# A change to a kernel

A Trainium2 kernel in Tile. Each change is traced through the code before it is run; then its result is given, and at the end why.

## The inputs

From the reference program:

~~~python
D_MODEL = 1024
BATCH = 1
SEQ = 1024
DEPTH = 1
DEC_BATCH = 1
DEC_SEQ = 32
PAST_LEN = 1024
CHUNK = 64
D_MIX = D_MODEL
D_CONV = D_MIX // 2
CONV_WIDTH = 31
CONV_BUF = CONV_WIDTH - 1
D_HGRN = D_MIX - D_CONV
HGRN_HEADS = 4
HGRN_DK = D_HGRN // HGRN_HEADS
HGRN_DV = D_HGRN // HGRN_HEADS
D_IN = 2 * D_CONV + 4 * D_HGRN
SPLITS = (D_CONV, 2 * D_CONV, 2 * D_CONV + D_HGRN, 2 * D_CONV + 2 * D_HGRN, 2 * D_CONV + 3 * D_HGRN)
N_MEM = 256
MEM_HEADS = 4
MEM_HEAD_DIM = D_MODEL // MEM_HEADS
D_FF = 2816
EPS = 1e-6
kernel_name = 'hymba_conformer_hgrn2_streaming_step'
_first_inputs = setup_inputs
~~~

The reference program's inputs, by name, type and shape:

~~~text
x_prompt: float32 [1, 1024, 1024]
x_sample: float32 [1, 32, 1024]
mem_prompt: float32 [1, 256, 1024]
state_conv: float32 [1, 1, 30, 512]
state_hgrn: float32 [1, 1, 4, 128, 128]
cache_mem_k: float32 [1, 1, 256, 4, 256]
cache_mem_v: float32 [1, 1, 256, 4, 256]
ffn1_norm: float32 [1, 1024]
ffn1_w_gate: float32 [1, 1024, 2816]
ffn1_w_up: float32 [1, 1024, 2816]
ffn1_w_down: float32 [1, 2816, 1024]
mix_norm: float32 [1, 1024]
w_in: float32 [1, 1024, 3072]
conv_dw: float32 [1, 31, 512]
conv_dw_b: float32 [1, 512]
conv_ln_g: float32 [1, 512]
conv_ln_b: float32 [1, 512]
hgrn_lb: float32 [2, 512]
hgrn_norm: float32 [1, 4, 128]
w_out: float32 [1, 1024, 1024]
mem_norm: float32 [1, 1024]
mem_wk: float32 [1, 1024, 1024]
mem_wv: float32 [1, 1024, 1024]
xattn_norm: float32 [1, 1024]
xattn_wq: float32 [1, 1024, 1024]
xattn_wo: float32 [1, 1024, 1024]
ffn2_norm: float32 [1, 1024]
ffn2_w_gate: float32 [1, 1024, 2816]
ffn2_w_up: float32 [1, 1024, 2816]
ffn2_w_down: float32 [1, 2816, 1024]
final_norm: float32 [1024]
~~~

## The kernel

This version passes the check below. Parts that the changes do not touch are left out, as marked.

~~~python
from contextlib import ExitStack
import concourse.bass as bass
import concourse.tile as tile
from concourse import mybir
from concourse.masks import make_identity
from concourse._compat import with_exitstack
F32 = mybir.dt.float32
F32R = mybir.dt.float32r
I32 = mybir.dt.int32
AF = mybir.ActivationFunctionType
ALU = mybir.AluOpType
AX = mybir.AxisListType
PSUM = bass.MemoryType.PSUM
# ... lines 14 to 16 left out
KT = D // P
# ... lines 18 to 21 left out
NF = DFF // P
TH = 528
QB = TH // 2
KH = KT // 2
RT = 88
NH = 4
# ... lines 28 to 32 left out
NCT = DC // P
# ... lines 34 to 36 left out
BLK = ((0, 384), (384, 384), (768, 288))
# ... lines 38 to 41 left out
RATE_LAST = 1.4
# ... lines 43 to 47 left out
BACK = 4
GATE = 1
AHEAD = 4
NJ = NF // 2
NM2 = KT // 2
# ... lines 53 to 58 stand in the diff
ORDERED = {mybir.EngineType.DVE, mybir.EngineType.PE}
@with_exitstack
def trunk(ctx: ExitStack, tc: tile.TileContext, a: dict, o: list):
    nc = tc.nc
    act, dve, pool, pe = nc.scalar, nc.vector, nc.gpsimd, nc.tensor
    (y_p, y_s, ncv_p, nhg_p, nmk, nmv, ncv_s, nhg_s) = o
    const = ctx.enter_context(tc.tile_pool(name="const", bufs=1))
    wpool = ctx.enter_context(tc.tile_pool(name="wpool", bufs=3))
# ... lines 67 to 70 left out
    def two(name):
        return psum["two"].tile([P, 2, 512], F32, tag="ps2", name=name)
# ... lines 73 to 76 left out
    act.activation(ones[:, 0:1], ones[:, 1:2], AF.Copy)
# ... lines 78 to 83 left out
    rows = [("ffn1_norm", 8), ("mix_norm", 8), ("xattn_norm", 8), ("ffn2_norm", 8), ("final_norm", 8),
            ("mem_norm", 8), ("conv_dw_b", 4), ("conv_ln_g", 4), ("conv_ln_b", 4), ("hgrn_lb", 8), ("hgrn_norm", 4)]
    nrow = sum(n for _, n in rows)
    vecs = const.tile([P, nrow], F32, name="vecs")
    dwc = const.tile([P, CW * NCT], F32, name="dwc")
    col = {nm: sum(n for _, n in rows[:i]) for i, (nm, _) in enumerate(rows)}
# ... lines 90 to 92 left out
    def vec_rows(t, r0, part):
        for nm, n in part:
# ... lines 95 to 97 left out
            elif len(src.shape) == 2:
# ... lines 99 to 105 left out
    def other_vectors(sp):
        n0 = rows[0][1]
        vrow = sp.tile([nrow - n0, P], F32, name="vrow")
        vec_rows(vrow, 0, rows[1:])
# ... lines 110 to 140 left out
    fast = set()
    def fetch():
        j = state["dma"]
        src, d1 = units[j]
# ... lines 145 to 163 left out
    def w_now(i):
        while state["split"] <= i:
            split()
        return wsplit.pop(i)
    def split():
# ... lines 169 to 172 left out
        src, d1 = units[j]
        w = src.shape[1] * src.shape[2]
        hi = wpool.tile([P, 1024], F32R, tag="whi", name=f"whi{j}")[:, :w]
        lo = wpool.tile([P, 1024], F32R, tag="wlo", name=f"wlo{j}")[:, :w]
# ... lines 177 to 187 left out
    side = []
    def bg(gen, rate=1.0, start=False):
        job = [gen, rate, 0.0]
        if start:
            next(gen)
        side.append(job)
        return job
    def tick():
        for job in list(side):
# ... lines 197 to 204 left out
    def drain(job):
        if job in side:
            for _ in job[0]:
                pass
            side.remove(job)
# ... lines 210 to 213 left out
        while job in side:
            yield
        yield from gen
    def proj_steps(w, mcol, rhs, ks, name, by_block=False):
        hi, lo = w
        pt = [bank(f"{name}_{b}") for b in range(3)]
        outs = [pt[b][:, :BLK[b][1]] for b in range(3)]
# ... lines 221 to 229 left out
        for _ in pj[1]:
# ... lines 231 to 243 left out
    def split_to(hi, lo, src, g=None):
# ... lines 245 to 250 left out
    def split_x(x, m, nm, sl=slice(0, T)):
# ... lines 252 to 261 left out
    def rsqrt(r, v, s):
        dve.tensor_scalar(r.bitcast(I32), v.bitcast(I32), -0.5, float(0x5F3759DF), ALU.mult, ALU.add)
        for _ in range(3):
# ... lines 265 to 267 left out
    def col_sums(src, width, pc, c0=0):
        offs = [o for o in range(0, width - P + 1, P)] + ([width - P] if width % P else [])
        for j, o in enumerate(offs):
# ... lines 271 to 277 left out
    def diags(cs, c0, w):
        out, at_ = [], c0
        for c, o in cs:
# ... lines 281 to 285 left out
            out.append((dg[:, skip:skip + n], at_ - c0, n))
# ... lines 287 to 295 left out
    def norm_root(wait=2):
# ... lines 297 to 299 left out
        for _ in range(wait):
            yield
        for c0, w in BLK:
            act.activation(r_t[:, c0:c0 + w], spread(cs, c0, w), AF.Copy)
            yield
    DORDER = ("a11", "s1", "s2", "s3", "a22", "s4", "a12")
    DSRC = {"a11": ((0, 0),), "s1": ((0, 1), (0, 0)), "s2": ((1, 1),), "s3": ((1, 1), (0, 1)), "a22": ((1, 0),),
            "s4": ((1, 1),), "a12": ((1, 0),)}
    def kp(w, c0, n):
        return w[0].rearrange("(k p) n -> p k n", p=P)[:, :, c0:c0 + n]
    def ffn_units(pre):
        up = []
# ... lines 312 to 318 stand in the diff
        for nm in DORDER:
            for u in range(NU):
                ids = []
                for r, c in DSRC[nm]:
                    parts, i, end = [], u * KT, min((u + 1) * KT, NJ * NM2)
                    while i < end:
                        mp, j = divmod(i, NJ)
                        n = min(end - i, NJ - j)
                        parts.append((i - u * KT, wd[r][:, j:j + n, (c * NM2 + mp) * P:(c * NM2 + mp + 1) * P]))
                        i += n
                    ids.append(unit(parts, end - u * KT))
                down[nm, u] = ids
                fast.update(ids)
        return up, down
    plan1 = ffn_units("ffn1")
    u_mem = {}
    for nm in ("mem_wk", "mem_wv"):
# ... lines 336 to 350 left out
    for h in range(NH):
        if h:
            wo_units(h - 1)
        if h + 1 < NH:
            q_units(h + 1)
# ... lines 356 to 362 stand in the diff
        return slice(i * TH, (i + 1) * TH)
    def pair(ap):
        return ap.rearrange("p (u q) -> p u q", u=2)
    def own(lp, j, shape, dt, name):
        return lp.tile(shape, dt, tag=f"own{j}", name=name, bufs=1)
    class Left:
        OWN = ("a11", "a12", "a22")
        LENT = {"s2": (0, 0), "s3": (KH, 0), "s1": (0, 1), "s4": (KH, 1)}
        def __init__(self, lp):
            self.lp, self.made, self.whole = lp, {}, set()
            self.slots = [(nm, k) for nm in ("a11", "s2", "s3", "s1", "a12", "s4")
                          for k in range(2 if nm == "a12" else KH)]
        def at(self, nm, k):
            if (nm, k) not in self.made:
                if nm in self.OWN:
                    t = own(self.lp, self.OWN.index(nm) * KH + k, [P, 2, TH], F32R, nm)
# ... lines 379 to 383 left out
        def put(self, nm, k, src):
            t = self.at(nm, k)
            act.activation(t[:, 0], src, AF.Copy)
            yield
            dve.tensor_tensor(t[:, 1], src, f32(t[:, 0]), ALU.subtract)
            if k == KH - 1:
                self.whole.add(nm)
    class Blocks:
        def __init__(self, up, tp):
            self.gen, self.tp, self.made = self.make(up), tp, []
        def block(self, src):
            n = len(self.made)
            if n % 2 == 0:
                self.hi = wpool.tile([P, 1024], F32R, tag="whi", name="vhi")
                self.lo = wpool.tile([P, 1024], F32R, tag="wlo", name="vlo")
            sl = slice(n % 2 * 512, n % 2 * 512 + 512)
            hi, lo = self.hi[:, sl], self.lo[:, sl]
            act.activation(hi, src, AF.Copy)
# ... lines 402 to 408 stand in the diff
                state["split"] = jb + 1
                b = {"a11": ra[:, :512], "a12": ra[:, 512:], "s4": rb[:, 512:]}
                b12, b22 = rb[:, :512], rb[:, 512:]
# ... lines 412 to 419 stand in the diff
                        diff("a22", b["s2"], b["a12"])
                    if nm == "s3":
                        diff("s3", b22, b12)
                    self.block(b[nm])
                    yield
        def ready(self, n):
# ... lines 426 to 436 stand in the diff
        def place(self, n):
            return self.left.at(*self.left.slots[n % (2 * NJ)])
        def split(self, n):
            while self.ns < min(n, self.n):
                self.load(self.ns + HRAW)
                t, s = self.raw.pop(self.ns), self.place(self.ns)
                self.ns += 1
                split_to(s[:, 0], s[:, 1], t)
            self.load(self.ns + HRAW)
    class DownBlocks:
        def __init__(self, down, lp):
            self.gen, self.lp, self.made = self.make(down), lp, []
        def make(self, down):
            keep = {}
            for nm in DORDER:
                for u in range(NU):
                    ids = down[nm, u]
                    while state["dma"] < min(ids[-1] + 3, len(units)):
                        fetch()
                    n = units[ids[0]][1]
                    raw = [wraw.pop(i)[:, :n * P] for i in ids]
                    state["split"] = ids[-1] + 1
                    src = raw[0]
                    if nm == "s1":
                        keep[u] = own(self.lp, 6 + u, [P, 2 * TH], F32, "keep")[:, :n * P]
                        dve.tensor_tensor(keep[u], raw[0], raw[1], ALU.subtract)
                        src = keep[u]
                    elif nm == "s2":
                        dve.tensor_tensor(keep[u], raw[0], keep[u], ALU.subtract)
                        src = keep[u]
                    elif nm == "s3":
                        dve.tensor_tensor(src, raw[0], raw[1], ALU.subtract)
                    elif nm == "a22":
                        dve.tensor_tensor(keep[u], keep[u], raw[0], ALU.subtract)
                        src = keep[u]
                    hi = wpool.tile([P, 1024], F32R, tag="whi", name="vhi")[:, :n * P]
                    lo = wpool.tile([P, 1024], F32R, tag="wlo", name="vlo")[:, :n * P]
                    act.activation(hi, src, AF.Copy)
                    dve.tensor_tensor(lo, src, f32(hi), ALU.subtract)
                    self.made.append((hi.rearrange("p (k n) -> p k n", k=n), lo.rearrange("p (k n) -> p k n", k=n)))
                    yield
        def ready(self, n):
            while len(self.made) < n and next(self.gen, 0) is None:
                pass
# ... lines 481 to 497 stand in the diff
                pe.matmul(outs[u], hi[:, k, :], A[:, 1, k, q], start=False, stop=False)
            for u in range(2):
# ... lines 500 to 511 stand in the diff
            for o, (tu, ru) in zip(outs, parts):
                if side:
# ... lines 514 to 525 stand in the diff
            def comb(nm, x, y, op, t=None):
                h[nm] = t if t is not None else self.tile(1)
                dve.tensor_tensor(h[nm], h[x], h[y], op)
                self.send(nm, j, h[nm])
            for b, nm in (((0, 0), "a11"), ((0, 1), "a12"), ((1, 1), "a22")):
                if key == b:
                    self.send(nm, j, h[key])
            if "s1" not in h and all(b in h for b in ((0, 0), (1, 0), (1, 1))):
                comb("s1", (1, 0), (1, 1), ALU.add)
                comb("s3", (0, 0), (1, 0), ALU.subtract, h[1, 0])
                comb("s2", "s1", (0, 0), ALU.subtract)
            if "s2" in h and (0, 1) in h:
                comb("s4", (0, 1), "s2", ALU.subtract)
                del self.h[j]
        def product(self, v, nm, pt, start=True):
            blocks = self.blocks
            blocks.ready(v + 1 + AHEAD)
            hi, lo = blocks.made[v]
            blocks.made[v] = None
            for k in range(KH):
                l = self.left.at(nm, k)
                kw = {"skip_group_check": True} if not start else {}
                for u in range(2):
                    o, q = pt[:, u, :QB], slice(u * QB, (u + 1) * QB)
                    pe.matmul(o, hi[:, k, :], l[:, 0, q], start=start and k == 0, stop=False, **kw)
                    pe.matmul(o, hi[:, k, :], l[:, 1, q], start=False, stop=False, **kw)
                for u in range(2):
                    o, q = pt[:, u, :QB], slice(u * QB, (u + 1) * QB)
                    pe.matmul(o, lo[:, k, :], l[:, 0, q], start=False, stop=k == KH - 1, **kw)
# ... lines 555 to 563 stand in the diff
                    if side == 0:
                        self.g[key] = t = t if t is not None else self.tile()
                        act.activation(t, src, AF.Silu)
                    else:
                        dve.tensor_tensor(self.g[key], self.g[key], src, ALU.mult)
                        self.whole(f // 2, key)
                def rest():
                    if "u3" not in t:
                        return
                    if "s1" in B and (1, 1) not in t:
                        c = t[1, 1] = self.tile(side)
                        dve.tensor_tensor(c, t["u3"], B["s1"], ALU.add)
                        done((1, 1), c)
                    if "a22" in B and (1, 0) not in t and (1, 1) in t:
# ... lines 578 to 595 stand in the diff
                        B[nm] = pt[:, :, :QB]
                        self.product(v, nm, pt)
                        if nm == "a11":
                            B1 = pt
                            t["p1"] = self.tile(side)
                            act.activation(t["p1"], B[nm], AF.Copy)
                        elif nm == "s2":
                            dve.tensor_tensor(t["p1"], t["p1"], B[nm], ALU.add)
                        elif nm == "s3":
# ... lines 605 to 619 stand in the diff
            xs = x[:, k, half(hf)]
            dve.scalar_tensor_tensor(xs, xs, gcol(gain, k), r_t[:, half(hf)], ALU.mult, ALU.mult)
        def puts(*todo):
            last = None
            for nm, k, src in todo:
                g = left.put(nm, k, src)
# ... lines 626 to 632 left out
        def add(dst, p_, q, op):
            dve.tensor_tensor(dst, p_, q, op)
        for k in range(KT):
            norm_x(k, 0)
            yield
        yield from puts(*[("a11", k, x[:, k, h0]) for k in range(KH)])
# ... lines 639 to 644 stand in the diff
        yield from puts(*[("a22", k, x[:, KH + k, h1]) for k in range(KH)])
# ... lines 646 to 664 stand in the diff
    def down_phase(hid, blocks, x, up_, last):
        U = [up_.tile([P, 2, QB], F32, name=f"u{mp}") for mp in range(NM2)]
        def load_x(m, hf):
            nc.sync.dma_start(out=x[:, m, half(hf)], in_=xd[m, :, half(hf)])
        def add(m, hf, p_, by=0.5):
            xs = pair(x[:, m, half(hf)])
            dve.scalar_tensor_tensor(xs, p_, by, xs, ALU.mult, ALU.add)
        def take(nm, mp, p_):
            u, m, n = U[mp], mp, mp + NM2
            if nm == "a11":
                act.activation(u, p_, AF.Copy)
                add(m, 0, p_)
            elif nm == "s1":
                add(n, 1, p_)
                add(n, 0, p_)
            elif nm == "s2":
                dve.tensor_tensor(u, u, p_, ALU.add)
                add(n, 0, u)
            elif nm == "s3":
                dve.tensor_tensor(u, u, p_, ALU.add)
                add(m, 1, u)
                add(n, 1, u)
                last(n, 1)
            elif nm == "a22":
                add(m, 1, p_, -0.5)
                last(m, 1)
            elif nm == "s4":
                add(n, 0, p_)
                last(n, 0)
            else:
                add(m, 0, p_)
                last(m, 0)
        loads = {"a11": lambda mp: ((mp, 0), (mp + NM2, 1)), "s1": lambda mp: ((mp + NM2, 0),),
                 "s2": lambda mp: ((mp, 1),)}
        for pi, nm in enumerate(DORDER):
            for mp in range(NM2):
                pt = two("pdn")
                for k in range(NJ):
                    i = mp * NJ + k
                    if i % KT == 0:
                        blocks.ready(pi * NU + i // KT + 3)
                        hi, lo = blocks.made[pi * NU + i // KT]
                    if pi == 0 and mp == 0:
                        hid.split(k + 1 + HLOOK)
                    hid.split((pi + 1) * NJ + (i + 1) // NM2)
                    l = hid.place(pi * NJ + k)
# ... lines 711 to 713 left out
                    wh, wl = hi[:, i % KT, :], lo[:, i % KT, :]
                    for u in range(2):
                        o, q = pt[:, u, :QB], slice(u * QB, (u + 1) * QB)
                        pe.matmul(o, wh, l[:, 0, q], start=k == 0, stop=False)
                        pe.matmul(o, wh, l[:, 1, q], start=False, stop=False)
                    for u in range(2):
                        o, q = pt[:, u, :QB], slice(u * QB, (u + 1) * QB)
                        pe.matmul(o, wl, l[:, 0, q], start=False, stop=k == NJ - 1)
                    tick()
                take(nm, mp, pt[:, :, :QB])
    def ffn_psum(st):
        psum["two"] = st.enter_context(tc.tile_pool(name="ps2", bufs=3, space=PSUM, reuse_waits="tile"))
        psum["one"] = st.enter_context(tc.tile_pool(name="ps1", bufs=2, space=PSUM, reuse_waits="tile"))
# ... lines 727 to 730 left out
    xs0 = ExitStack()
    x0p = xs0.enter_context(tc.tile_pool(name="x0p", bufs=1, side="right", reuse_waits="tile"))
    x = x0p.tile([P, KT, T], F32, name="x0")
    lps = ExitStack()
    lp = lps.enter_context(tc.tile_pool(name="left1", bufs=1))
    left = Left(lp)
    tps = ExitStack()
    tp = tps.enter_context(tc.tile_pool(name="t1", bufs=1, reuse_waits="tile"))
    up1, down1 = plan1
# ... lines 740 to 756 stand in the diff
        ss = const.tile([P, NR], F32, name="ss")
        rv = const.tile([P, 2, NR], F32, name="rv")
        g1 = tp.tile([rows[0][1], P], F32, name="g1")
        rowt = [own(lp, j, [P, 2 * TH], F32, "row")[:RT, :D] for j in range(NR)]
        def load_rows(hf, sl):
# ... lines 762 to 768 left out
        def first_weights():
            ws = []
            for j in range(2):
                t = wpool.tile([P, 1024], F32, tag="wraw", name=f"wraw{j}", bufs=4)
                hi = wpool.tile([P, 1024], F32R, tag="whi", name=f"whi{j}")
                lo = wpool.tile([P, 1024], F32R, tag="wlo", name=f"wlo{j}")
                ws.append((t, hi, lo))
                U.w[0, j] = tuple(w.rearrange("p (a b) -> p a b", a=KT) for w in (hi, lo))
            state["dma"] = state["split"] = 2
            for c in range(2):
                load_rows(0, slice(c * 512, (c + 1) * 512))
                for j in range(2):
                    nc.sync.dma_start(out=ws[j][0][:, c * 512:(c + 1) * 512].rearrange("p (a b) -> p a b", a=KH),
                                      in_=units[j][0][:, c * KH:(c + 1) * KH, :])
            for c in range(2):
                yield
                for t, hi, lo in ws:
                    sl = slice(c * 512, (c + 1) * 512)
                    act.activation(hi[:, sl], t[:, sl], AF.Copy)
                    dve.tensor_tensor(lo[:, sl], t[:, sl], f32(hi[:, sl]), ALU.subtract)
# ... lines 789 to 796 left out
        def root_rows(hf):
            for u in range(2):
                pr = bank("pr")
                for j in range(HR // 2):
                    c = hf * HR + u * HR // 2 + j
                    dg = const.tile([P, P], F32, tag="dg", name="dg", bufs=3)
                    dve.tensor_scalar(dg[:RT, :RT], ident[:RT, :RT], rv[:RT, 0, c:c + 1], None, ALU.mult)
                    pe.matmul(pr[:, j * RT:j * RT + RT], ones[:RT, :], dg[:RT, :RT], start=True, stop=True)
                act.activation(r_t[:, hf * TH + u * QB:hf * TH + (u + 1) * QB], pr[:, :QB], AF.Copy)
        def turn(hf, k):
            px = [bank("pxt") for _ in range(2)]
            for j in range(HR):
# ... lines 809 to 811 left out
                if hf == k == 0:
                    for _ in range(AWAKE):
                        pe.transpose(pw[:, 0, :P], ident, ident)
            g = gcol("ffn1_norm", k)
            sls = [slice(hf * TH + u * QB, hf * TH + (u + 1) * QB) for u in range(2)]
            for u in range(2):
                act.activation(A[:, 0, k, sls[u]], px[u][:, :QB], AF.Copy, scale=g)
            for u in range(2):
                dve.tensor_copy(x[:, k, sls[u]], px[u][:, :QB])
                dve.scalar_tensor_tensor(A[:, 1, k, sls[u]], px[u][:, :QB], g, f32(A[:, 0, k, sls[u]]),
                                         ALU.mult, ALU.subtract)
            nc.sync.dma_start(out=xd[k, :, half(hf)], in_=x[:, k, half(hf)])
        pw = two("warm")
        for _ in range(WARM):
            pe.transpose(pw[:, 0, :P], ident, ident)
        U = Up(up1, tp)
        vec_rows(g1, 0, rows[:1])
        fw = first_weights()
# ... lines 830 to 838 stand in the diff
        for i, (hf, k) in enumerate(seq):
            if i == 2:
                next(fw)
            if i + 1 < len(seq):
                turn(*seq[i + 1])
# ... lines 844 to 871 stand in the diff
    tps.close()
    hps.close()
    xs1 = ExitStack()
    x1p = xs1.enter_context(tc.tile_pool(name="x1p", bufs=1, side="right", reuse_waits="tile"))
    x = x1p.tile([P, KT, T], F32, name="x")
    memp = xs1.enter_context(tc.tile_pool(name="memp", bufs=1, side="right", reuse_waits="tile"))
    mT = []
    def mem_prep():
        mT.extend(own(lp, 6 + j, [P, 2, 2, NM], F32R, "mT") for j in range(4))
        for mt in range(2):
            t = own(lp, 10 + mt, [P, 2 * TH], F32, "mem")[:, :D]
# ... lines 883 to 894 stand in the diff
                for kk in range(4):
                    pe.transpose(pt[:, kk * P:(kk + 1) * P], t[:, (hf * 4 + kk) * P:(hf * 4 + kk + 1) * P], ident)
                for kk in range(4):
                    k = hf * 4 + kk
                    split_to(mT[k // 2][:, 0, k % 2, mt * P:(mt + 1) * P], mT[k // 2][:, 1, k % 2, mt * P:(mt + 1) * P],
                             pt[:, kk * P:(kk + 1) * P], gcol("mem_norm", k))
                yield
    sums = [0, 0]
    def last1(m, hf):
        sum_sq(memp, x, m, sl=half(hf), w=TH, first=not sums[hf])
# ... lines 905 to 911 stand in the diff
    drain(jm[0])
    fps.close()
    kvd = dram.tile([2, 2, P, D], F32, name="kvd")
    def normed():
        for _ in range(2):
            yield
        yield from norm_root()
# ... lines 919 to 924 left out
    psum["one"] = psx.enter_context(tc.tile_pool(name="ps", bufs=8, space=PSUM, reuse_waits="tile"))
    with tc.tile_pool(name="kvst", bufs=1, reuse_waits="tile") as kp_:
        jn = bg(normed())
        for ni, (nm, dst) in enumerate((("mem_wk", nmk), ("mem_wv", nmv))):
            for c in range(2):
                pk = [bank(f"pkv{mt}") for mt in range(2)]
                for q, ui in enumerate(u_mem[nm, c]):
# ... lines 932 to 940 left out
                for mt in range(2):
                    kv = kp_.tile([P, 512], F32, tag="kv", name="kv", bufs=2)
                    act.activation(kv, pk[mt], AF.Copy)
                    nc.sync.dma_start(out=dst[0, 0].rearrange("m h d -> m (h d)")[mt * P:(mt + 1) * P, c * 512:(c + 1) * 512],
                                   in_=kv)
                    nc.sync.dma_start(out=kvd[ni, mt, :, c * 512:(c + 1) * 512], in_=kv)
        drain(jn)
# ... lines 948 to 954 left out
    with tc.tile_pool(name="heads", bufs=1, reuse_waits="tile") as hp, tc.manual_schedule(engines=ORDERED):
# ... lines 956 to 977 left out
        def taps():
            left = {ct: 0 for ct in range(NCT)}
            turn_ = 0
            while left:
                ready = [ct for ct in left if glu_done[ct]][:2]
# ... lines 983 to 1003 left out
        def layer_norm():
            YB = YX // 3
            plan, cur = {}, {}
            def sums(b, sl):
                s1, s2 = tmp("l1", 2)[:, :YB], tmp("l2", 2)[:, :YB]
# ... lines 1009 to 1015 left out
            def centre(b, sl, cts):
                s1, s2 = cur[b]
# ... lines 1018 to 1020 left out
            def squares(b):
                s1, s2 = cur[b]
# ... lines 1023 to 1098 left out
        drain(bg(new_conv()))
# ... lines 1100 to 1175 left out
        def stage_b(h):
# ... lines 1177 to 1179 left out
            todo = {}
# ... lines 1181 to 1205 left out
            def outs(b, j, o0, n, chs, cur):
# ... lines 1207 to 1232 left out
                dve.scalar_tensor_tensor(uy[:, h, c0:c0 + w], cur["py", b][:, :w], gcol("hgrn_norm", h), st["g"][b],
                                         ALU.mult, ALU.mult)
# ... lines 1235 to 1249 left out
        jb = None
        jtaps[1] = RATE_HEAD
        for h in range(NH):
            st = ST[h] = {}
            if h:
                jb = bg(stage_b(h - 1))
# ... lines 1256 to 1258 left out
            drain(jf)
            jq = bg(evac("q", pt, st), start=True)
            pt = proj(w_of(u_head[h]["i"]), 0, a_rhs, ALLK, "phi")
            drain(jq)
            if jb is not None:
                drain(jb)
            drain(bg(evac("i", pt, st)))
            ja = bg(stage_a(h))
            if h < NH - 1:
                pt = proj(w_of(u_head[h]["g"]), 0, a_rhs, ALLK, "phg")
                drain(ja)
                drain(bg(evac("g", pt, st)))
        drain(jtaps)
        ja[1] = 2.0
        jy = bg(fill_a())
        jb = bg(chain_after(ja, stage_b(NH - 1)), RATE_LAST)
        pt = proj(w_of(u_head[NH - 1]["g"]), 0, a_rhs, ALLK, "phg")
        drain(ja)
        drain(jy)
        drain(bg(evac("g", pt, st)))
        po0 = proj_steps(w_of(u_out[0]), 0, a_rhs, ALLK, "pwo")
        for _ in range(KT - 1):
            next(po0[1])
            tick()
        drain(jb)
        drain(bg(last_out()))
        finish(po0)
    xs2 = ExitStack()
    x2p = xs2.enter_context(tc.tile_pool(name="x2p", bufs=1, side="right", reuse_waits="tile"))
# ... lines 1288 to 1290 left out
    with tc.tile_pool(name="outp", bufs=1, reuse_waits="tile") as op:
# ... lines 1292 to 1301 left out
        for m in range(KT):
            ja = bg(refill()) if m == KT - 1 else None
            pt = proj(w_of(u_out[m]), 0, a_rhs, ALLK, "pwo") if m else po0[0]
            drain(ja)
# ... lines 1306 to 1310 left out
        jr = bg(sums())
        pq0 = proj(w_of(u_q[0][0]), 0, a_rhs, ALLK, "pq")
        drain(jr)
    mixo.close()
    with tc.tile_pool(name="attn", bufs=1, reuse_waits="tile") as ap:
# ... lines 1316 to 1414 left out
        def do_wo(h, last=None):
# ... lines 1416 to 1418 left out
            for j in range(2):
                w = w_of(u_wo[h][j])
                for jm in range(4):
# ... lines 1422 to 1425 left out
                    if last is not None:
                        last(m)
        do_q(0)
        for h in range(NH):
            js = bg(chain(scores(h), mix_values(h)), RS0 if h == 0 else RS)
# ... lines 1431 to 1434 left out
            drain(js)
        def last_wo(m):
            nc.sync.dma_start(out=xd[m], in_=x[:, m, :])
            split_x(x, m, "ffn2_norm")
            if m == KH:
                G[0] = [bank("cg")[:, :QB] for _ in range(2)]
            while m >= KH and len(ahead) < m:
                U.step(G[0], 0, 0, 0, len(ahead))
                ahead.append(m)
# ... lines 1444 to 1448 left out
        up2, down2 = plan2
        U = Up(up2, None)
        G, ahead = {}, []
        of = OF[NH - 1]
        for j in range(2):
            wh, wl = w_of(u_wo[NH - 1][j])
            for jm in range(4):
                m = j * 4 + jm
                ws = slice(jm * P, (jm + 1) * P)
                for hf in range(2):
                    pt = two("pwa")
                    for k in range(2):
                        qs = [slice(hf * TH + u * QB, hf * TH + (u + 1) * QB) for u in range(2)]
                        for u in range(2):
                            pe.matmul(pt[:, u, :QB], wh[:, k, ws], of[:, 0, k, qs[u]], start=k == 0, stop=False)
                            pe.matmul(pt[:, u, :QB], wh[:, k, ws], of[:, 1, k, qs[u]], start=False, stop=False)
                        for u in range(2):
                            pe.matmul(pt[:, u, :QB], wl[:, k, ws], of[:, 0, k, qs[u]], start=False, stop=k == 1)
                    xs = pair(x[:, m, half(hf)])
                    dve.tensor_tensor(xs, pt[:, :, :QB], xs, ALU.add)
                last_wo(m)
    lps = ExitStack()
    lp = lps.enter_context(tc.tile_pool(name="left2", bufs=1, reuse_waits="tile"))
    left = Left(lp)
    tps = ExitStack()
    tp = U.tp = tps.enter_context(tc.tile_pool(name="t2", bufs=1, reuse_waits="tile"))
# ... lines 1475 to 1482 stand in the diff
                for hf in range(2):
                    act.activation(sq[hf], pair(x[:, m, half(hf)]), AF.Square)
                    rs = pair(r_t[:, half(hf)])
                    dve.tensor_tensor(rs, rs, sq[hf], ALU.add)
                yield
            yield
            pc = pcr[:, 0, QB:]
            offs = col_sums(r_t, T, pc)
            cs = list(zip(col_root(pc, len(offs), D), offs))
            for _ in range(ROOT):
                yield
            for c0 in range(0, T, QB):
                u = c0 // QB % 2
                for dg, o, n in diags(cs, c0, QB):
# ... lines 1497 to 1523 stand in the diff
    x3p = xs1.enter_context(tc.tile_pool(name="x3p", bufs=1, side="right", reuse_waits="tile"))
    x = x3p.tile([P, KT, T], F32, name="x3")
    Y, sums = {}, [0, 0]
    def y_tile(tt):
        if tt not in Y:
            Y[tt] = own(lp, 6 + tt if tt < 5 else 11, [P, 2 * TH], F32, "y")[:, :D]
        return Y[tt]
    def last2(m, hf):
        sum_sq(x3p, x, m, sl=half(hf), w=TH, first=not sums[hf])
        sums[hf] += 1
        act.activation(x[:, m, half(hf)], x[:, m, half(hf)], AF.Copy, scale=gcol("final_norm", m))
        if hf == 1 and sums[1] == KT:
            bg(first_tokens(), 0.2)
        if hf == 0 and m % 2:
            end = sums[0] == KT
            job = bg(last_tokens(m - 1, end), 1.0)
            if end:
                drain(job)
    def at_tok(tt):
        return slice(tt * P, (tt + 1) * P) if tt < 8 else slice(T - P, T)
    def col_norm(tts):
        pc = bank("pc")
        for j, tt in enumerate(tts):
            pe.matmul(pc[:, j:j + 1], r_t[:, at_tok(tt)], ones[:, 0:1], start=True, stop=True)
        return col_root(pc, len(tts), D)
    def first_tokens():
        for _ in range(2):
# ... lines 1551 to 1557 left out
        for i, tt in enumerate(tts):
            y = y_tile(tt)
            for j in range(2):
# ... lines 1561 to 1563 left out
                act.activation(y[:, j * 512:(j + 1) * 512], px, AF.Copy, scale=rr[:, i:i + 1])
# ... lines 1565 to 1569 left out
    def last_tokens(m0, end):
        if not end:
            for _ in range(5):
                yield
        pt = two("pxf")
# ... lines 1575 to 1606 left out
def kernel(**inputs):
# ... lines 1608 to 1611 left out
    arrays, args, outs = {}, {}, []
    for name in _INS:
        v = _np.ascontiguousarray(inputs[name])
        arrays[f"in_{name}"] = v
        args[name] = nc.dram_tensor(f"in_{name}", v.shape, mybir.dt.from_np(v.dtype), kind="ExternalInput").ap()
    for i, shape in enumerate(_OUTS):
        outs.append(nc.dram_tensor(f"out_{i}", shape, F32, kind="ExternalOutput").ap())
# ... lines 1619 to 1622 left out
~~~

## The check

Each version is built for the chip and then run in the instruction-level simulator with its race detector on. The run must end, and the outputs must be finite and agree with the reference within bounds. A version can fail by a data race, a semaphore race, a deadlock, NaN or inf, wrong values, a read of memory that it has not written, or a refusal by the build. The simulator fills memory that was never written with NaN and refuses most reads of bytes that still belong to an earlier tile. Tile gives a tile its slot at its first write; tiles of one tag take their slots in the order in which the code first writes them, while other ready work may be reordered; a deadlock over slots is found when the kernel is built.

## Change 1, to the kernel above

~~~diff
--- before.py
+++ after.py
@@ -53,6 +53,7 @@
 NU = -(-NJ * NM2 // KT)
 HRAW = 4
 HLOOK = 3
+PLAIN = 3
 BEHIND = 2
 ROOT = 4
 START = {mybir.EngineType.DVE, mybir.EngineType.PE, mybir.EngineType.Activation}
@@ -312,7 +313,7 @@
         for f in range(0, NF, 2):
             for nm in ("_w_gate", "_w_up"):
                 up.append(tuple(unit(kp(a[pre + nm], (f + i) * P, P), KT) for i in range(2)))
-                if f:
+                if len(up) > PLAIN:
                     fast.update(up[-1])
         wd = a[pre + "_w_down"][0].rearrange("(j r p) n -> r p j n", r=2, p=P)
         down = {}
@@ -356,7 +357,6 @@
     wo_units(NH - 1)
     plan2 = ffn_units("ffn2")
     ORDER = ("a11", "s2", "s3", "a12", "s1", "a22", "s4")
-    ORDER1 = ("a11", "a22", "a12", "s1", "s2", "s3", "s4")
     hd = dram.tile([len(DORDER), NJ, P, TH], F32, name="hd")
     xd = dram.tile([KT, P, T], F32, name="xd")
     def half(i):
@@ -402,7 +402,7 @@
             dve.tensor_tensor(lo, src, f32(hi), ALU.subtract)
             self.made.append((hi.rearrange("p (k n) -> p k n", k=KH), lo.rearrange("p (k n) -> p k n", k=KH)))
         def make(self, up):
-            for i, (ja, jb) in enumerate(up):
+            for ja, jb in up:
                 while state["dma"] < min(jb + 3, len(units)):
                     fetch()
                 ra, rb = wraw.pop(ja), wraw.pop(jb)
@@ -412,8 +412,8 @@
                 def diff(nm, x, y):
                     b[nm] = self.tp.tile([P, 512], F32, tag="wt", name=f"b_{nm}", bufs=3)
                     dve.tensor_tensor(b[nm], x, y, ALU.subtract)
-                for nm in ORDER if i else ORDER1:
-                    if nm in ("s2", "a22") and "s1" not in b:
+                for nm in ORDER:
+                    if nm == "s2":
                         diff("s1", b12, b["a11"])
                         diff("s2", b22, b["s1"])
                     if nm == "a22":
@@ -426,11 +426,14 @@
             while len(self.made) < n and next(self.gen, 0) is None:
                 pass
     class Hidden:
-        def __init__(self, left, rp):
+        def __init__(self, left, rp, flush):
             self.left, self.rp, self.raw, self.nl, self.ns = left, rp, {}, 0, 0
+            self.flush = flush
             self.n = len(DORDER) * NJ
         def load(self, n):
             while self.nl < min(n, self.n, self.ns + HRAW):
+                if self.nl % NJ == NJ - 1:
+                    self.flush()
                 t = self.raw[self.nl] = self.rp.tile([P, TH], F32, tag="hraw", name="hraw", bufs=HRAW)
                 nc.sync.dma_start(out=t, in_=hd[self.nl // NJ, self.nl % NJ])
                 self.nl += 1
@@ -481,17 +484,17 @@
     class Up:
         def __init__(self, up, tp):
             self.up, self.tp, self.late, self.g = up, tp, None, {}
-            self.w, self.h = {}, {}
+            self.w, self.h, self.pend = {}, {}, []
         def tile(self, side=0):
             if side and self.late:
                 return self.late.tile([P, 2, QB], F32, tag="t", name="t", bufs=12)
             return self.tp.tile([P, 2, QB], F32, tag="t", name="t", bufs=7)
-        def weight(self, side, i):
-            if (side, i) not in self.w:
-                self.w[side, i] = w_now(self.up[side][i])
-            return self.w[side, i]
-        def step(self, outs, side, i, hf, k):
-            hi, lo = self.weight(side, i)
+        def weight(self, p, i):
+            if (p, i) not in self.w:
+                self.w[p, i] = w_now(self.up[p][i])
+            return self.w[p, i]
+        def step(self, outs, p, i, hf, k):
+            hi, lo = self.weight(p, i)
             for u in range(2):
                 q = slice(hf * TH + u * QB, hf * TH + (u + 1) * QB)
                 pe.matmul(outs[u], hi[:, k, :], A[:, 0, k, q], start=k == 0, stop=False)
@@ -500,12 +503,15 @@
                 q = slice(hf * TH + u * QB, hf * TH + (u + 1) * QB)
                 pe.matmul(outs[u], lo[:, k, :], A[:, 0, k, q], start=False, stop=k == KT - 1)
             tick()
-        def plain(self, side, i, hf):
+        def plain(self, p, i, hf, mid=None):
             X = two("cx")
             for k in range(KT):
-                self.step([X[:, u, :QB] for u in range(2)], side, i, hf, k)
-            self.take(side, i, hf, [X[:, :, :QB]])
-        def take(self, side, i, hf, outs):
+                if k == 3 and mid:
+                    mid()
+                self.step([X[:, u, :QB] for u in range(2)], p, i, hf, k)
+            self.take(p, i, hf, [X[:, :, :QB]])
+        def take(self, p, i, hf, outs):
+            side = p % 2
             r = pair(r_t[:, half(hf)])
             t = self.g[hf, i] if side else self.tile()
             parts = [(t, r)] if len(outs) == 1 else [(t[:, u], r[:, u]) for u in range(2)]
@@ -514,12 +520,17 @@
                     dve.tensor_tensor(tu, tu, ru, ALU.mult)
                 dve.tensor_tensor(tu, o, tu if side else ru, ALU.mult)
             if side:
-                self.whole(0, (hf, i))
+                self.whole(p // 2, (hf, i))
+                self.flush()
             else:
                 act.activation(t, t, AF.Silu)
                 self.g[hf, i] = t
         def send(self, nm, j, t):
-            nc.sync.dma_start(out=hd[DORDER.index(nm), j], in_=t.rearrange("p u q -> p (u q)"))
+            self.pend.append((hd[DORDER.index(nm), j], t.rearrange("p u q -> p (u q)")))
+        def flush(self):
+            for dst, src in self.pend:
+                nc.sync.dma_start(out=dst, in_=src)
+            self.pend.clear()
         def whole(self, j, key):
             g, h = self.g, self.h.setdefault(j, {})
             h[key] = g.pop(key)
@@ -555,9 +566,9 @@
                 tick()
         def fast(self, left, blocks, before, more, after):
             self.left, self.blocks = left, blocks
-            v, n = 0, 7 * len(self.up[2:])
-            for p in range(2, len(self.up)):
-                side, f, order = p % 2, p - p % 2, ORDER1 if p == 2 else ORDER
+            v, n = 0, 7 * len(self.up[PLAIN:])
+            for p in range(PLAIN, len(self.up)):
+                side, f = p % 2, p - p % 2
                 B, t = {}, {}
                 def done(key, t, pt=None):
                     src = pt if pt is not None else t
@@ -578,18 +589,18 @@
                         c = t[1, 0] = t["u3"]
                         dve.tensor_tensor(c, c, B["a22"], ALU.subtract)
                         done((1, 0), c)
-                for nm in order:
+                for nm in ORDER:
                     while nm not in left.whole:
                         next(before[0], None)
                     if nm == "s4":
-                        drain(before)
+                        if p == PLAIN:
+                            drain(before)
+                            self.late = more()
                         self.product(v, nm, B0, False)
                         dve.tensor_tensor(t["p1"], t["p1"], B["s1"], ALU.add)
                         done((0, 1), t["p1"])
                     elif nm == "a12":
                         self.product(v, nm, B1, False)
-                        if p == 3:
-                            self.late = more()
                         done((0, 0), None, B["a11"])
                     else:
                         pt = two(f"p{nm}")
@@ -605,15 +616,12 @@
                             t["u3"] = self.tile(side)
                             dve.tensor_tensor(t["u3"], t["p1"], B[nm], ALU.add)
                             rest()
-                        elif nm == "a22" and order is ORDER1:
-                            c = self.tile(side)
-                            act.activation(c, B[nm], AF.Copy)
-                            B[nm] = c
                         else:
                             B0 = pt if nm == "s1" else B0
                             rest()
                     v += 1
                     after(n - v)
+                    self.flush()
     def build(left, x, gain, free, blocks):
         h0, h1 = half(0), half(1)
         def norm_x(k, hf):
@@ -639,6 +647,8 @@
         while "own" not in free:
             yield
         yield from puts(*[("a12", k, x[:, KH + k, h0]) for k in range(KH)])
+        while "rows" not in free:
+            yield
         for k in range(KT):
             norm_x(k, 1)
             yield
@@ -646,19 +656,19 @@
         for k in range(KH):
             add(x[:, KH + k, h1], x[:, KH + k, h1], x[:, k, h1], ALU.add)
             yield
+        for k in range(KH):
             add(x[:, k, h1], x[:, k, h0], x[:, k, h1], ALU.subtract)
             yield
             add(x[:, k, h0], x[:, KH + k, h1], x[:, k, h0], ALU.subtract)
             yield
             add(x[:, KH + k, h0], x[:, KH + k, h0], x[:, k, h0], ALU.subtract)
             yield
-        todo = [("s1", KH, h1, 1), ("s2", 0, h0, 0), ("s3", 0, h1, 0), ("s4", KH, h0, 1)]
+        todo = [("s2", 0, h0, 0), ("s3", 0, h1, 0), ("s1", KH, h1, 1), ("s4", KH, h0, 1)]
         while todo:
             job = next((j for j in todo if j[3] in free), None)
             if job is None:
                 yield
                 continue
-            blocks.ready(2)
             todo.remove(job)
             nm, k0, h, _ = job
             yield from puts(*[(nm, k, x[:, k0 + k, h]) for k in range(KH)])
@@ -740,17 +750,32 @@
     hps = ExitStack()
     hrs = ExitStack()
     H = {}
-    def late_pool(xs, j, left):
+    def late_pool(xs, j, left, U):
         xs.close()
         hr = hrs.enter_context(tc.tile_pool(name=f"hraw{j}", bufs=1, side="right", reuse_waits="tile"))
-        H["hid"] = Hidden(left, hr)
+        H["hid"] = Hidden(left, hr, U.flush)
         return hps.enter_context(tc.tile_pool(name=f"late{j}", bufs=1, side="right", reuse_waits="tile"))
     def down_ahead(n, down):
+        if n == 3:
+            H["down"] = DownBlocks(down, lp)
+        if n <= 3:
+            H["down"].ready((3, 2, 1, 1)[n])
         if n <= 6:
             H["hid"].split(H["hid"].ns + 2)
-        if n == 1:
-            H["down"] = DownBlocks(down, lp)
-            H["down"].ready(2)
+    def rest_plain(mid=None):
+        U.weight(1, 1)
+        U.weight(2, 0)
+        for hf in range(2):
+            for s in range(2):
+                if hf == s == 1:
+                    U.weight(2, 1)
+                U.plain(1, s, hf, mid)
+                mid = None
+        for hf in range(2):
+            for s in range(2):
+                U.plain(2, s, hf)
+            blocks.ready(2)
+            free.add(hf)
     with tc.manual_schedule(engines=START):
         NR = T // RT
         HR = NR // 2
@@ -830,9 +855,15 @@
         next(fw)
         load_rows(1, slice(0, D))
         vec_cols(g1, 0, rows[0][1])
-        blocks = Blocks(up1[2:], tp)
+        blocks = Blocks(up1[PLAIN:], tp)
         free = set()
         jb = build(left, x, "ffn1_norm", free, blocks)
+        def gates(hf, G):
+            root_rows(hf)
+            if hf:
+                free.add("rows")
+            for s in range(2):
+                U.take(0, s, hf, [G[s][:, :, :QB]])
         seq = [(hf, k) for hf in range(2) for k in range(KT)]
         turn(*seq[0])
         next(fw)
@@ -844,28 +875,23 @@
             else:
                 free.add("own")
             if k == 0:
-                G = [two("cg") for _ in range(2)]
+                G0, G = G if hf else None, [two("cg")]
             if k == HR:
                 roots(hf)
             if i == KT + 2:
                 U.weight(1, 0)
             for s in range(2):
+                if s == 1 and k == 0:
+                    if hf:
+                        gates(0, G0)
+                        job = bg(jb)
+                    G.append(two("cg"))
                 U.step([G[s][:, u, :QB] for u in range(2)], 0, s, hf, k)
             for tt in ((), (0,), (1,), (2,), (3,), (4, 5), (), ())[k]:
                 square(hf * HR + tt)
-            if k == KT - 1:
-                root_rows(hf)
-                for s in range(2):
-                    U.take(0, s, hf, [G[s][:, :, :QB]])
-                if hf == 0:
-                    job = bg(jb)
-        U.weight(1, 1)
-        for hf in range(2):
-            for s in range(2):
-                U.plain(1, s, hf)
-            free.add(hf)
+        rest_plain(lambda: gates(1, G))
         def more():
-            t = late_pool(xs0, 1, left)
+            t = late_pool(xs0, 1, left, U)
             bg(other_vectors(t), 0.1)
             return t
         U.fast(left, blocks, job, more, lambda n: down_ahead(n, down1))
@@ -883,12 +909,14 @@
             ms = memp.tile([P, 6], F32, tag="ms", name="ms", bufs=2)
             nc.sync.dma_start(out=t, in_=a["mem_prompt"][0, mt * P:(mt + 1) * P, :])
             yield
+            yield
             for hf in range(2):
                 act.activation(bank("pmq"), t[:, hf * 512:(hf + 1) * 512], AF.Square, accum_out=ms[:, hf:hf + 1])
             dve.tensor_tensor(ms[:, 2:3], ms[:, 0:1], ms[:, 1:2], ALU.add)
             dve.tensor_scalar(ms[:, 3:4], ms[:, 2:3], 1.0 / D, EPS, ALU.mult, ALU.add)
             rsqrt(ms[:, 4:5], ms[:, 3:4], ms[:, 5:6])
             dve.tensor_scalar(t, t, ms[:, 4:5], None, ALU.mult)
+            yield
             yield
             for hf in range(2):
                 pt = bank("pmt")
@@ -905,7 +933,7 @@
         sums[hf] += 1
         nc.sync.dma_start(out=xd[m, :, half(hf)], in_=x[:, m, half(hf)])
         if sums == [1, KT]:
-            jm.append(bg(mem_prep(), 0.1))
+            jm.append(bg(mem_prep(), 0.2))
     jm = []
     with tc.manual_schedule(engines=START):
         down_phase(H["hid"], H["down"], x, memp, last1)
@@ -1475,8 +1503,8 @@
     hps = ExitStack()
     hrs = ExitStack()
     with tc.manual_schedule(engines=START):
-        blocks = Blocks(up2[2:], tp)
-        free = {"own"}
+        blocks = Blocks(up2[PLAIN:], tp)
+        free = {"own", "rows"}
         def norm2(pcr):
             for m in range(KT - BEHIND, KT):
                 sq = [tp.tile([P, 2, QB], F32, tag="t", name="sq", bufs=7) for _ in range(2)]
@@ -1497,27 +1525,26 @@
                     pe.matmul(pcr[:, u, o:o + n], ones, dg, start=True, stop=True)
                 act.activation(r_t[:, c0:c0 + QB], pcr[:, u, :QB], AF.Copy)
                 yield
+        G[1], G[2] = two("cg"), two("cg")
+        def opening():
+            yield from norm2(two("pcr"))
+            U.take(0, 0, 0, G[0])
+            yield
+            U.take(0, 1, 0, [G[1][:, :, :QB]])
+            yield
+            yield from build(left, x, "ffn2_norm", free, blocks)
+        job = bg(opening())
         while len(ahead) < KT:
             U.step(G[0], 0, 0, 0, len(ahead))
             ahead.append(KT)
-        G[1], G[2] = two("cg"), two("cg")
-        jr = bg(norm2(two("pcr")))
         for gi, (s, hf) in ((1, (1, 0)), (2, (0, 1))):
             for k in range(KT):
                 U.step([G[gi][:, u, :QB] for u in range(2)], 0, s, hf, k)
-        drain(jr)
-        U.take(0, 0, 0, G[0])
-        U.take(0, 1, 0, [G[1][:, :, :QB]])
         U.take(0, 0, 1, [G[2][:, :, :QB]])
-        job = bg(build(left, x, "ffn2_norm", free, blocks))
         U.weight(1, 0)
         U.plain(0, 1, 1)
-        U.weight(1, 1)
-        for hf in range(2):
-            for s in range(2):
-                U.plain(1, s, hf)
-            free.add(hf)
-        U.fast(left, blocks, job, lambda: late_pool(xs2, 2, left), lambda n: down_ahead(n, down2))
+        rest_plain()
+        U.fast(left, blocks, job, lambda: late_pool(xs2, 2, left, U), lambda n: down_ahead(n, down2))
     tps.close()
     hps.close()
     xs1 = ExitStack()
~~~

### Trace

**Step 1. The hunks in order.**
- `PLAIN = 3`: gate 0, up 0 and now gate 1 run as plain matmuls; `fast.update` starts from index 3.
- `ORDER1` goes, and the block order is always `ORDER`.
- `Hidden` gets `flush`, called before the read of the last `j` of a row of `hd`.
- `Up`: `p` replaces `side`; `send` appends to `pend`; `flush` issues the DMAs; `plain` gets `mid`.
- `fast`: starts at `PLAIN`; `more()` moves to `s4` of the first product; flush after each product.
- `build`: waits for "rows", loops split, `todo` reordered, `blocks.ready(2)` removed.
- `down_ahead`, `rest_plain`, `gates`: new order of PSUM tag `ps2` (3 slots), `whi`/`wlo` (3 slots), `t` (7 slots).
- `mem_prep`: two more yields, rate 0.2.
- Second FFN: norm, two takes and build become one background job, `opening`.

**Step 2. Indices of PLAIN.** `up` is flat: gate0, up0, gate1, up1, ... with 22 entries. After the append of index 3, `len(up)` is 4 > 3, so indices 3 to 21 are fast. `Blocks(up1[PLAIN:])` takes the same 19, giving 133 blocks, and `n = 7 * len(self.up[PLAIN:])` agrees. 133 is odd, so the last `vhi` tile has one half written; `made[132]` names only that half.

At p=3, side is 1 and f is 2. Its factor must be in `self.g`. Plain p=2 stores `self.g[hf, i]`; `done` multiplies `self.g[key]`, key (0,0) for a11+a12, which are the h0 halves of x. Key is (token half, column tile) in both. Plain p=1 pops its four keys through `whole` before p=2 writes them. The names match.

**Step 3. PSUM slots at the start.** Warm holds one slot; hf=0 takes two for `G`. At hf=1, k=0, the new `G[0]` takes warm's slot, whose last use was in `turn(0,0)`. Then `gates(0, G0)` reads both old tiles, and only afterwards is `G[1]` first written. `rest_plain` opens `X` in the other old slot, and at k=3 `gates(1, G)` reads both. Three live tiles, three slots. `root_rows` uses `bank`, whose `px` tiles were already evacuated. `roots(0)` ran at k=6, before `gates(0)`. Every release stands earlier in program order than the write that needs it.

**Step 4. Weight slots.** Units 0, 1, 2 fill three `whi` slots. `U.weight(1,1)` takes unit 0's and `U.weight(2,0)` unit 1's; both were last read in the main loop. `U.weight(2,1)` takes that of (1,0), last read by `plain(1,0,1)` just before. `blocks.ready(2)` comes after `plain(2,1,0)` and takes (1,1)'s slot, finished with `plain(1,1,1)`. Product v=0 asks for 5 blocks, two more tiles, in the slots of (2,0) and (2,1), both read out.

At the end: n=3 means v=130 is next. The tiles (130,131) and (132) are live, (128,129) is done, so `ready(1)` has a slot. n=1: `ready(2)` takes that of (130,131). n=0: `ready(3)` takes that of 132. The tuple `(3,2,1,1)[n]` fits exactly this.

**Step 5. The seven `t` slots.** Can p=3 run out, as `late` is unset until `s4`? Live: four gates from p=2, then `p1` and `u3`; at s1 `c` makes seven. At a22, `done((1,0), c)` reaches `comb("s1")`, an eighth tile. `c` was last read by the multiply of `done((1,1))`, and `u3` by the multiply just issued, both on DVE. So s1 and s2 have two free slots; p1 stays for s4. Slots come from a free pool, so an older live gate need not be waited for. If the pool were a strict ring, s1 would want g00, which `s2` still reads; the pool is described as taking free slots, so this closes, though with little margin. `s4` takes from `late`, set before its product.

In plain p=1, four gates plus s1, s2, s4 make seven. `self.flush()` in `take` issues their stores before p=2's gates are written, so those slots come back.

**Step 6. Deferred stores.** Is a tile changed between `send` and `flush`? `comb("s3", ..., h[1,0])` overwrites (1,0), which is never sent as itself; a11, a12, a22 and s1 are not written again. 

Does `Hidden` read `hd` before its store is issued? NJ = 11. At n=6 loads reach 6, n=5: 8, n=4: 10, n=3: 12, which includes index 10, that is a11 with j=10. That tile was queued in the a12 product just finished, and `if self.nl % NJ == NJ - 1: self.flush()` issues it first. Index 21 (s1, j=10) is read later, in the down phase, after the last flush. Earlier j are flushed per product, so Tile sees write before read.

Writes into `left` slots: after a11 slots 0 and 1 (a11), after s2 slots 2 and 3, then s2, s3, s1; each is past its last product of p=21.

**Step 7. build.** `norm_x(k,1)` needs r_t half 1: `free.add("rows")` follows `root_rows(1)`. s2 and s3 lie in A's half 0 and wait for `free` 0, set after both `plain(2,s,0)`; half 1 likewise. The split loops keep, per k, s1 before s3, s2, s4. `while nm not in left.whole` pulls the generator, and both flags are set by then. `drain(before)` precedes `more()`, so x0 is closed only after its last read is emitted.

**Step 8. opening in the second FFN.** One step of `G[0]` remains, then 8 for G[1] and 8 for G[2]: 17 ticks at rate 1. norm2 has 2+1+4+4 = 11 yields, so take of G[0] falls on tick 12 and of G[1] on tick 13. G[0] is complete at tick 1, G[1] at tick 9. `U.take(0, 0, 1, G[2])` needs r_t half 1, written by tick 11. G[1], G[2] and pcr fill three slots; the next `cx` finds pcr's and G[1]'s read out. The body of `tick` is left out; the margin is four ticks. `free` holds "own" and "rows" from the outset.

**Step 9. Names.** `rest_plain` binds `U`, `blocks` and `free` late, and all are set before each call. `G0, G = G if hf else None, ...` does not evaluate G at hf=0. `mem_prep` still ends by `drain(jm[0])`.

**Step 10. Weighing.** No fault was found. The riskiest access is the eighth `t` tile at p=3, closed by the multiplies in `done` that end `c` and `u3`; next is the read of `hd[0, 10]`, closed by `self.flush()` in `load`. The forecast is a pass, with a slot deadlock as the residual danger.

Verdict before the run: it passes the check (chance of passing: 82 in 100).

### Result

The version passed the check. It also gave the right result on a Trainium2 chip.

## Why change 1 passed

A near version read memory that it had not written, or went out of bounds:

~~~text
RuntimeError: Attempt to read data for sbuf tensor r_t_75 (id: 9) accessed memory that's uninitialized
~~~

From that version to this one:

~~~diff
--- before.py
+++ after.py
@@ -648,4 +648,6 @@
             yield
         yield from puts(*[("a12", k, x[:, KH + k, h0]) for k in range(KH)])
+        while "rows" not in free:
+            yield
         for k in range(KT):
             norm_x(k, 1)
@@ -859,4 +861,6 @@
         def gates(hf, G):
             root_rows(hf)
+            if hf:
+                free.add("rows")
             for s in range(2):
                 U.take(0, s, hf, [G[s][:, :, :QB]])
@@ -1501,5 +1505,5 @@
     with tc.manual_schedule(engines=START):
         blocks = Blocks(up2[PLAIN:], tp)
-        free = {"own"}
+        free = {"own", "rows"}
         def norm2(pcr):
             for m in range(KT - BEHIND, KT):
~~~

The easiest break is the order between the background `build` and the second half of `r_t`. The job starts at hf=1, k=0, right after `gates(0, G0)`. `root_rows(1)` comes only with `rest_plain(lambda: gates(1, G))`, at `if k == 3 and mid`. "own" is set in the last trip of the loop. Before `gates(1, G)` there remain two steps of that trip and three of the first `plain`, five ticks in all. Unless held back, `build` can pass its a12 puts in that time and reach `norm_x(k, 1)`, which reads `r_t[:, half(hf)]`.

Tile orders a read behind writes already emitted. A read emitted before any write has no producer to wait for. `while "rows" not in free` holds the generator, and `free.add("rows")` follows `root_rows(hf)` for hf=1. This rule comes from the code and the message.

The near version lacks exactly these lines, and its message names `r_t` as uninitialized. The reading instruction is likely `norm_x(0, 1)`; the message names only the tensor, and the bodies of `puts` and `tick` are partly left out.

In the second FFN `yield from norm2(two("pcr"))` fills `r_t` before `build` in the same generator. `free = {"own", "rows"}` is there because nothing adds "rows" later.

The trace in hindsight. Step 7 decided it: it ties `norm_x(k,1)` to `free.add("rows")` after `root_rows(1)`, the very lines the near version lacks. It does not count how close the read would come without them, and step 10 ranks the eighth `t` tile and `hd[0, 10]` as riskier. The recount agrees: 133 blocks, 11 yields in `norm2`, 17 ticks, loads of 6, 8, 10 and 12.

Step 5 rested on the description of the pool as taking free slots, and step 8 on the left-out body of `tick`. The pass settles that neither the seven `t` slots nor the takes in `opening` fail in this version. By step 5's own count a strict ring would have deadlocked at `comb("s1")`, so the pass also speaks against one.

To carry over. When a change starts a background generator earlier or delays the code that fills a buffer it reads, check that the write is emitted before the generator's first read: a flag set after that write holds the generator, or the buffer is filled before it, as in the second FFN. Where a flag is used, check too that every other user of the generator sets the flag.
